# A change to a kernel

A Trainium2 kernel in raw Bass. Each change is traced through the code before it is run; then its result is given, and at the end why.

## The inputs

From the reference program:

~~~python
D_MODEL = 1024
BATCH = 1
SEQ = 512
DEPTH = 2
GRID_W = 64
CTX_LEN = 256
N_MIXERS = 4
N_PER_TYPE = tuple(len(range(m, DEPTH, N_MIXERS)) for m in range(N_MIXERS))
NORM_EPS = 1e-6
CHUNK = 64
HG_DK = 128
HG_HEADS = D_MODEL // HG_DK
HG_DV = D_MODEL // HG_HEADS
HG_WIDTH = HG_HEADS * HG_DK
AT_HD = 64
AT_HEADS = D_MODEL // AT_HD
AT_KV_HEADS = AT_HEADS // 4
AT_GROUP = AT_HEADS // AT_KV_HEADS
AT_Q_DIM = AT_HEADS * AT_HD
AT_KV_DIM = AT_KV_HEADS * AT_HD
AT_QKV_DIM = AT_Q_DIM + 2 * AT_KV_DIM
AT_WINDOW = 128
AT_BLOCK = 128
ROPE_BASE = 10000.0
AXIS_DIM = AT_HD // 2
RT_DK = 256
RT_HEADS = D_MODEL // RT_DK
RT_DV = 2 * RT_DK
RT_QK_DIM = RT_HEADS * RT_DK
RT_V_DIM = RT_HEADS * RT_DV
RT_IN_DIM = 2 * RT_QK_DIM + 2 * RT_V_DIM
RW_HEAD = 64
RW_HEADS = D_MODEL // RW_HEAD
RW_DECAY_LORA = max(32, int(round(1.8 * D_MODEL ** 0.5 / 32)) * 32)
RW_AAA_LORA = max(32, int(round(1.8 * D_MODEL ** 0.5 / 32)) * 32)
RW_GN_EPS = 64e-5
D_FF = 2816
F32 = jnp.float32
~~~

The reference program's inputs, by name, type and shape:

~~~text
x: float32 [1, 512, 1024]
c: float32 [1, 1024]
ctx: float32 [1, 256, 1024]
c_ctx: float32 [1024]
ada_w: float32 [2, 1024, 6144]
ada_b: float32 [2, 6144]
norm1_g: float32 [2, 1024]
norm2_g: float32 [2, 1024]
ffn_w_up: float32 [2, 1024, 5632]
ffn_conv_w: float32 [2, 3, 3, 2816]
ffn_conv_b: float32 [2, 2816]
ffn_w_down: float32 [2, 2816, 1024]
hg_w_in: float32 [1, 1024, 5120]
hg_lb_logits: float32 [3, 1024]
hg_norm_g: float32 [1, 128]
hg_w_out: float32 [1, 1024, 1024]
at_w_qkv: float32 [1, 1024, 1536]
at_b_qkv: float32 [1, 1536]
at_sink: float32 [1, 16]
at_w_out: float32 [1, 1024, 1024]
rt_w_in: float32 [0, 1024, 6144]
rt_decay_exp: float32 [0, 2, 4]
rt_w_out: float32 [0, 2048, 1024]
rw_mix: float32 [0, 6, 1024]
rw_w_rkv: float32 [0, 3, 1024, 1024]
rw_w0: float32 [0, 2, 1024]
rw_w1: float32 [0, 2, 1024, 64]
rw_w2: float32 [0, 2, 64, 1024]
rw_a0: float32 [0, 2, 1024]
rw_a1: float32 [0, 2, 1024, 64]
rw_a2: float32 [0, 2, 64, 1024]
rw_g1: float32 [0, 1024, 160]
rw_g2: float32 [0, 160, 1024]
rw_k_k: float32 [0, 1024]
rw_k_a: float32 [0, 1024]
rw_r_k: float32 [0, 16, 64]
rw_ln_w: float32 [0, 1024]
rw_ln_b: float32 [0, 1024]
rw_w_out: float32 [0, 1024, 1024]
final_norm_g: float32 [1024]
~~~

## The kernel

This version passes the check below. Parts that the changes do not touch are left out, as marked.

~~~python
from contextlib import ExitStack
import concourse.bass as bass
from concourse import mybir
F32 = mybir.dt.float32
F32R = mybir.dt.float32r
BF16 = mybir.dt.bfloat16
U8 = mybir.dt.uint8
ALU = mybir.AluOpType
ACT = mybir.ActivationFunctionType
AX = mybir.AxisListType
P = 128
D = 1024
KC = D // P
CTX, LAT = 256, 512
TOK = CTX + LAT
NCH = TOK // P
# ... lines 17 to 25 left out
FWD = list(range(NCH))
BWD = list(range(CCH - 1, -1, -1)) + list(range(NCH - 1, CCH - 1, -1))
# ... lines 28 to 30 left out
HG_HALVES = [(slice(HG0, 512), slice(0, 384)), (slice(512, HG1), slice(384, TOK))]
# ... lines 32 to 40 left out
NB = 3
AHEAD = 2
SH1, SC1, G1, SH2, SC2, G2 = range(6)
SMALL = {}
# ... lines 45 to 49 left out
NSMALL = _at
# ... lines 51 to 53 left out
    def add(self, n=1):
        self.n += n
        return self
# ... lines 57 to 64 left out
def trunk(nc, small_in, x_in, ada_in, w_in, ident_in, masks_in, rope_in, rot_in, tri_in, out):
    ctx = ExitStack()
    with ctx:
        def sb(name, shape, dt=F32, scope=ctx):
            return scope.enter_context(nc.sbuf_tensor(name, shape, dt))
        def sem(name):
            return ctx.enter_context(nc.semaphore(name))
        X = sb("X", [P, KC, TOK])
# ... lines 73 to 78 left out
        Y = sb("Y", [P, KC, TOK])
        with ExitStack() as s:
            WR = [sb(f"WR{i}", [P, KC, P], F32, s) for i in range(NB)]
        WL = [sb(f"WL{i}", [P, KC, P], F32R) for i in range(NB)]
        WH = [sb(f"WH{i}", [P, KC, P], F32R) for i in range(NB)]
# ... lines 84 to 88 left out
        ident = sb("ident", [P, P])
        ones = sb("ones", [P, 1])
        eps_t = sb("eps_t", [P, 1])
        sqrt_set = sb("sqrt_set", [P, 1])
        masks = sb("masks", [P, LEVELS + 1, P], U8)
        small = sb("small", [P, NSMALL])
# ... lines 95 to 101 left out
        std6 = sb("std6", [P, NCH])
        rstd6 = sb("rstd6", [P, NCH])
        cw = [sb(f"cw{i}", [P, 10]) for i in range(2)]
        def part(name):
            a, b = SMALL[name]
            return small[:, a:b]
# ... lines 108 to 117 left out
        with ExitStack() as s:
# ... lines 119 to 127 left out
            SF = sb("SF", [P, NCH - 1, P], F32, s)
            SB = sb("SB", [P, NCH - 1, P], F32, s)
# ... lines 130 to 137 left out
        with ExitStack() as s:
            KH = [sb(f"KH{i}", [P, TOK], F32R, s) for i in range(2)]
            KO = [sb(f"KO{i}", [P, TOK], F32R, s) for i in range(2)]
            QH = [sb(f"QH{i}", [P, 4, LAT], F32R, s) for i in range(2)]
            QO = [sb(f"QO{i}", [P, 4, LAT], F32R, s) for i in range(2)]
            AVT = sb("AVT", [P, TOK], F32, s)
            AV = [sb(f"AV{i}", [P, NCH, P], F32, s) for i in range(2)]
# ... lines 145 to 149 left out
            edge = sb("edge", [P, 9 * P], BF16, s)
            rot_sign = sb("rot_sign", [P, 1], F32, s)
            nsink = sb("nsink", [P, 16], F32, s)
            nmax = [sb(f"nmax{i}", [P, 1], F32, s) for i in range(4)]
            den = [sb(f"den{i}", [P, 1], F32, s) for i in range(4)]
            rden = [sb(f"rden{i}", [P, 1], F32, s) for i in range(4)]
        SLOT = [ctx.enter_context(nc.psum_tensor(f"slot{i}", [P, 1024], F32)) for i in range(2)]
        MA = ctx.enter_context(nc.psum_tensor("MA", [P, 1024], F32))
        MB = ctx.enter_context(nc.psum_tensor("MB", [P, 1024], F32))
        LAT_SLOTS = [t[:, a:a + LAT] for t in (SLOT[0], SLOT[1], MA) for a in (0, 512)]
        NS = len(LAT_SLOTS)
# ... lines 161 to 166 stand in the diff
        x_in_done = [sem(f"x_in_done{i}") for i in range(4)]
        ident_in_done, masks_in_done = sem("ident_in_done"), sem("masks_in_done")
        ada0_in = [sem(f"ada0_in{i}") for i in range(ADA_FIRST)]
        ada0_used = sem("ada0_used")
        w_in_done = [sem(f"w_in_done{i}") for i in range(NB)]
        piece_in = [sem(f"piece_in{i}") for i in range(4)]
        w_hi_done, w_split = sem("w_hi_done"), sem("w_split")
        tile_done = sem("tile_done")
        evacuated = [sem(f"evacuated{i}") for i in range(2)]
        slot_free = [sem(f"slot_free{i}") for i in range(NS)]
# ... lines 177 to 183 stand in the diff
        dve_step = sem("dve_step")
        gate_sig = sem("gate_sig")
        level_ready, scores_done, scores_read = sem("level_ready"), sem("scores_done"), sem("scores_read")
        keys_ready, keys_mixed = sem("keys_ready"), sem("keys_mixed")
        v_turned, v_ready = sem("v_turned"), sem("v_ready")
        kq_final, k_turned, kt_ready = sem("kq_final"), sem("k_turned"), sem("kt_ready")
        kv_done, states_ready = sem("kv_done"), sem("states_ready")
        early_hi, early_lo = sem("early_hi"), sem("early_lo")
        o_done, o_squared, o_evac, y_ready = sem("o_done"), sem("o_squared"), sem("o_evac"), sem("y_ready")
        conv_done, gelu_done, g_hi, g_lo = sem("conv_done"), sem("gelu_done"), sem("g_hi"), sem("g_lo")
        taps_ready = sem("taps_ready")
        rope_sum, rope_hi, roped = sem("rope_sum"), sem("rope_hi"), sem("roped")
        nsink_ready, edge_ready = sem("nsink_ready"), sem("edge_ready")
        at_scores, row_max, probs_ready, probs_scaled = sem("at_scores"), sem("row_max"), sem("probs_ready"), sem("probs_scaled")
        sink_col, rden_ready = sem("sink_col"), sem("rden_ready")
        p_turned, pt_ready, last_ready, pv_done, at_out = sem("p_turned"), sem("pt_ready"), sem("last_ready"), sem("pv_done"), sem("at_out")
        out_scaled, out_sent = sem("out_scaled"), sem("out_sent")
# ... lines 201 to 229 left out
        def spans(layer_tokens):
            lat = (slice(PL0, PE0), slice(CTX, TOK), 0)
            return [(slice(PC0, PL0), slice(0, CTX), 1), lat] if layer_tokens == TOK else [lat]
# ... lines 233 to 252 left out
        def _(sp):
            sp.dma_start(small[:, :], small_in).then_inc(small_in_done, 16)
            sp.dma_start(ident[:, :], ident_in).then_inc(ident_in_done, 16)
            for i in range(4):
                sp.dma_start(X[:, 2 * i:2 * i + 2, :], x_in[:, 2 * i:2 * i + 2, :]).then_inc(x_in_done[i], 16)
            for q in range(ADA_FIRST):
# ... lines 259 to 264 left out
                if q == 0:
                    for t in range(2):
                        sp.dma_start(WR[t][:, :, :], w_in[t]).then_inc(w_in_done[t], 16)
            sp.dma_start(WR[2][:, :, :], w_in[2]).then_inc(w_in_done[2], 16)
# ... lines 269 to 275 left out
            for t in range(NB, TILES):
                sp.wait_ge(tile_done, t - NB + 1)
                sp.dma_start(WR[t % NB][:, :, :], w_in[t]).then_inc(w_in_done[t % NB], 16)
# ... lines 279 to 285 left out
                    sp.dma_start(rotm[:, :], rot_in).then_inc(rope_done, 16)
                    sp.dma_start(tri[:, :, :], tri_in).then_inc(rope_done, 16)
            for c in range(KC):
                sp.wait_ge(out_scaled, c + 1)
                sp.dma_start(out[:, c, :], Y[:, c, CTX:TOK]).then_inc(out_sent, 16)
            sp.wait_ge(out_sent, 16 * KC)
        @block.gpsimd
        def _(pool):
            def split_heads():
                pool.wait_ge(tile_done, T_HGO)
                for h in range(HEADS - 1):
                    pool.wait_ge(y_ready, h + 1)
# ... lines 298 to 303 stand in the diff
                for u in range(len(UNITS)):
                    i, bi, r, part = UNITS[u]
                    hd, n = i * 8 + part * 4 + r, chunks(u)
                    if u >= NPB:
                        pool.wait_ge(p_turned, u - NPB + 1)
                    pool.tensor_scalar(PB[u % NPB][:, n * P:n * P + 1], nsink[:, hd:hd + 1], 1.0, 0.0, ALU.mult, ALU.add).then_inc(sink_col, 1)
                    if u >= 3:
                        scaled_probs(u - 3)
                for u in range(len(UNITS) - 3, len(UNITS)):
                    scaled_probs(u)
            def scaled_probs(u):
                n = chunks(u) * P
# ... lines 316 to 320 left out
        def _(pe):
            mm = nc.tensor.matmul
            turn = nc.tensor.transpose
            tile, rows, pieces, stats, sums, squares, parts = Tally(), Tally(), Tally(), Tally(), Tally(), Tally(), Tally()
            def chunk(c):
                return slice(PC0 + c * P, PC0 + (c + 1) * P)
            def begin_tile(s):
                assert tile.now() % 2 == s
                tile.add()
                pe.wait_ge(w_split, tile.now())
                if tile.some(2):
                    pe.wait_ge(evacuated[s], tile.half(2))
            def products(s, half, k, hi, lo, kn=KC, hg=False):
                po, to = HG_HALVES[half] if hg else spans(TOK)[half][:2]
                w = tile.now(1) if (tile.now(1)) % 2 == s else tile.now(2)
                mm(SLOT[s][:, po], WH[w % NB][:, k, :], hi[:, k, to], start=(k == 0), stop=False)
                mm(SLOT[s][:, po], WH[w % NB][:, k, :], lo[:, k, to], start=False, stop=False)
                last = mm(SLOT[s][:, po], WL[w % NB][:, k, :], hi[:, k, to], start=False, stop=(k == kn - 1))
                if half == 1 and k == kn - 1:
                    last.then_inc(tile_done, 1)
            def both_halves(s, k, hi, lo, kn=KC):
                w = tile.now(1) if (tile.now(1)) % 2 == s else tile.now(2)
                for part, (wt, x) in enumerate(((WH, hi), (WH, lo), (WL, hi))):
                    for po, to, _ in spans(TOK):
                        last = mm(SLOT[s][:, po], wt[w % NB][:, k, :], x[:, k, to], start=(k == 0 and part == 0), stop=(k == kn - 1 and part == 2))
# ... lines 346 to 381 left out
            def ada_turn():
# ... lines 383 to 385 left out
                turn(MB[:, 512:512 + P], ada_row(rows.now(1))[:, 0:P], ident[:, :]).then_inc(ada_turned, 1)
            def ada_products(src, k):
                for f in range(4):
                    c = 2 * k + f
                    for m in range(4):
                        last = mm(MB[32 * m:32 * m + 32, 0:P], silu_w[:, c, :], src(f)[:, m * P:(m + 1) * P], start=(c == 0), stop=(c == KC - 1))
# ... lines 392 to 409 left out
            def square_sums(first):
                sums.add(KC - 2)
                pe.wait_ge(sq_added, sums.now())
                for c in range(first, NCH):
                    mm(MA[:, c:c + 1], SSQ[:, c * P:(c + 1) * P], ones[:, :], start=(c == first), stop=False)
                squares.add(KC)
                pe.wait_ge(sq_ready, squares.now())
                for c in range(first, NCH):
                    last = mm(MA[:, c:c + 1], SQ[(KC - 1) % 2][:, c * P:(c + 1) * P], ones[:, :], start=False, stop=(c == NCH - 1))
                stats.add()
                last.then_inc(ss_ready, 1)
            def spread(first, dst=MB):
                pe.wait_ge(rstd_ready, stats.now())
# ... lines 423 to 431 stand in the diff
                pe.wait_ge(ada_ready, rows.now())
                square_sums(first)
                if more:
                    keep_busy(1)
                spread(first)
                if more:
# ... lines 438 to 444 stand in the diff
                for c in range(KC):
                    for m in range(4):
                        w = first_weights(q)[:, m // 2, c // 2, c % 2, (m % 2) * P:(m % 2) * P + P]
# ... lines 448 to 457 stand in the diff
                    level.add()
                    pe.wait_ge(level_ready, level.now())
                if n >= 0:
                    mixed.add()
                    pe.wait_ge(keys_mixed, mixed.now())
                if scored.some(0):
                    pe.wait_ge(scores_read, scored.now())
                scored.add()
                keys = KL[1] if n < 0 else KL[n % 2]
                w = P if scored.now() == 1 else 32 if n < 5 else 64
                for c in range(NCH):
                    for j in range(P // w):
# ... lines 470 to 477 left out
                        last = mm(MA[j * w:(j + 1) * w, PC0 + at:PC0 + at + w], keys[:, to:to + w], queries, start=True, stop=True)
                last.then_inc(scores_done, 1)
            def value_turn(b):
                for c in range(NCH):
                    last = turn(MB[:, chunk(c)], VT[:, c * P:(c + 1) * P], ident[:, :])
                last.then_inc(v_turned, 1)
            def key_value(b):
# ... lines 485 to 487 left out
                for plane, dst in ((0, MB), (1, MA)):
                    if dst is MA:
                        pe.wait_ge(scores_read, scored.now())
                    for c in range(NCH):
                        last = turn(dst[:, chunk(c)], KK[b][:, plane, c * P:(c + 1) * P], ident[:, :])
                    last.then_inc(k_turned, 1)
                for n, (kt, dst, order) in enumerate(((RF, MB, FWD), (RB, MA, BWD))):
                    pe.wait_ge(kt_ready, head.times(2, n - 1))
                    for c in order[:-1]:
                        t = slice(c * P, (c + 1) * P)
                        last = mm(dst[:, chunk(c)], kt[:, t], V[:, t], start=True, stop=True)
                    last.then_inc(kv_done, 1)
            def outputs(b):
                pe.wait_ge(states_ready, head.times(2, 0))
                for c in range(NCH):
                    t = slice(c * P, (c + 1) * P)
                    f, k = FWD.index(c), BWD.index(c)
                    last = mm(MB[:, chunk(c)], V[:, t], PS[:, t], start=True, stop=(f == 0 and k == 0))
                    if f > 0:
                        last = mm(MB[:, chunk(c)], SF[:, f - 1, :], QQ[b][:, FORE, t], start=False, stop=(k == 0))
                    if k > 0:
                        last = mm(MB[:, chunk(c)], SB[:, k - 1, :], QQ[b][:, BACK, t], start=False, stop=True)
                last.then_inc(o_done, 1)
            def head_sums():
                pe.wait_ge(o_squared, head.now())
                pe.wait_ge(o_evac, head.now())
                stats.add()
                w = TOK // 2
                for j in range(2):
                    last = mm(MB[32 * j:32 * j + 32, 0:w], ones[:, :].to_broadcast([P, 32]), RF[:, j * w:(j + 1) * w], start=True, stop=True)
                last.then_inc(ss_ready, 1)
            def head_spread():
                pe.wait_ge(rstd_ready, stats.now())
                w = TOK // 2
                for j in range(2):
                    rows32 = slice(32 * j, 32 * j + 32)
                    last = mm(MB[:, 512 - w + j * w:512 + j * w], ident[rows32, 32 * j:32 * j + 1].to_broadcast([32, P]), HEAD_RSTD[rows32, :], start=True, stop=True)
# ... lines 525 to 551 left out
                        ada_turn()
                for n in range(10):
                    if project:
                        s = (parity + n // 2) % 2
                        if n % 2 == 0:
                            begin_tile(s)
                        half_tile(s, n % 2, HH, HL, hg=True)
                    elif 2 <= n < HEADS + 1:
                        pe.wait_ge(early_lo, n - 1)
                        head_products(n - 2)
                    between(n)
            def head_products(k):
# ... lines 564 to 587 stand in the diff
            third_tile(TOK, hg=True)
            for j in range(3, 5):
                full_tile(j % 2, TOK, HH, HL, hg=True)
            head_step(0, 1, tail=False)
            for _ in range(3):
                head_step(1, 0)
                head_step(0, 1)
            for s in range(2):
                pe.wait_ge(evacuated[s], T_HGO // 2)
            for s in range(2):
                begin_tile(s)
            head_step(1, 0, project=False)
# ... lines 600 to 633 left out
            def value_turns(dst):
                for c in range(NCH):
                    last = turn(dst[:, chunk(c)], AVT[:, c * P:(c + 1) * P], ident[:, :])
                last.then_inc(v_turned, 1)
            def at_projections():
# ... lines 639 to 645 left out
                value_turns(MB)
# ... lines 647 to 649 left out
            def at_scores_of(k):
# ... lines 651 to 655 left out
                q = slice(bi * P, (bi + 1) * P)
                lat = slice(CTX + first * P, CTX + (first + n) * P)
                for po, to in ((slice(PC0, PL0), slice(0, CTX)), (slice(PL0, PL0 + n * P), lat)):
                    for e, (a, b) in enumerate(((QH, KH), (QH, KO), (QO, KH))):
                        for part, S in enumerate((MB, MA)):
                            hp = slice(64 * part, 64 * part + 64)
                            last = mm(S[:, po], a[i][hp, r, q], b[i][hp, to], start=(e == 0), stop=(e == 2))
                last.then_inc(at_scores, 2)
            def at_turn(u):
# ... lines 665 to 668 left out
                for c in range(4):
                    last = turn(SLOT[0][:, 512 * part + c * P:512 * part + (c + 1) * P], PB[u % NPB][:, c * P:(c + 1) * P], ident[:, :])
                if chunks(u) == 5:
# ... lines 672 to 674 left out
                    last = turn(SLOT[1][:, at:at + P], PB[u % NPB][:, 4 * P:5 * P], ident[:, :])
                last.then_inc(p_turned, 1)
            def at_values(v, cs):
# ... lines 678 to 686 left out
                for c in cs:
                    for part in range(2):
                        hp = slice(64 * part, 64 * part + 64)
                        probs = PT[v % 2][part][:, c, :, :] if c < 4 else PT5[v % 2][:, :, part, :]
                        last = mm(SLOT[1][hp, 512:1024], AV[i][:, at[c], hp], probs, start=(c == 0), stop=(c == n + 1))
                if cs[-1] == n + 1:
                    last.then_inc(pv_done, 1)
            def attention():
# ... lines 695 to 697 left out
                value_turns(SLOT[0])
# ... lines 699 to 718 left out
            def lat_begin():
                tile.add()
                pe.wait_ge(w_split, tile.now())
# ... lines 722 to 726 left out
            def lat_products(opened, k, kn, hi, lo):
                f, w = opened
                dst, t = LAT_SLOTS[f % NS], slice(CTX, TOK)
                mm(dst, WH[w % NB][:, k, :], hi[:, k, t], start=(k == 0), stop=False)
                mm(dst, WH[w % NB][:, k, :], lo[:, k, t], start=False, stop=False)
                last = mm(dst, WL[w % NB][:, k, :], hi[:, k, t], start=False, stop=(k == kn - 1))
# ... lines 733 to 767 left out
        def _(act):
            go = nc.scalar.activation
            tile, squares, norms, stats = Tally(), Tally(), Tally(), Tally()
            his, added = Tally(), Tally()
            high = Tally()
            def split_high(last):
                while high.now() <= min(last, TILES - 1):
                    t = high.now()
                    act.wait_ge(w_in_done[t % NB], 16 * (t // NB + 1))
                    go(WH[t % NB][:, :, :], WR[t % NB][:, :, :], ACT.Copy).then_inc(w_hi_done, 1)
# ... lines 778 to 783 left out
            go(sig_c[:, :, :], c_in, ACT.Sigmoid).then_inc(sig_ready, 1)
            act.wait_ge(lb_shifted, 1)
            go(lbt[:, 0:3, :], lbt[:, 0:3, :], ACT.Exp).then_inc(sig_ready, 1)
# ... lines 787 to 789 left out
            def head_std():
                stats.add()
                act.wait_ge(ss_ready, stats.now())
                go(HEAD_STD, MB[0:64, 0:TOK // 2], ACT.Sqrt, bias=eps_t[0:64, :], scale=1.0 / P).then_inc(std_ready, 1)
            def token_std(scale, first, src=MA):
                stats.add()
                act.wait_ge(ss_ready, stats.now())
                go(std6[:, first:NCH], src[:, first:NCH], ACT.Sqrt, bias=eps_t[:, :], scale=scale).then_inc(std_ready, 1)
            def square(c, t):
                if c >= 2:
                    act.wait_ge(sq_added, added.now() + max(1, c - 2))
                go(SQ[c % 2][:, t], X[:, c, t], ACT.Square).then_inc(sq_ready, 1)
            def norm_act(tokens, shift, tiles=None, ring=None):
                t = slice(TOK - tokens, TOK)
                for c in range(KC if tiles is not None else 0):
                    if c == 1:
                        go(sqrt_set[:, :], eps_t[:, :], ACT.Sqrt)
# ... lines 807 to 812 left out
                    square(c, t)
                added.add(KC - 2)
# ... lines 815 to 817 left out
                for c in range(KC):
# ... lines 819 to 822 left out
                    for _, to, v in spans(tokens):
                        last = go(HH[:, c, to], NT[c % 2][:, to], ACT.Identity, bias=ada[:, shift + c, v:v + 1])
                    last.then_inc(hi_ready, 1)
            def ada_copy():
                rows.add()
                act.wait_ge(pair_used, rows.times(2, -2 * ADA_FIRST))
                go(ada_row(rows.now(1))[:, 0:P], MB[:, 0:P], ACT.Copy).then_inc(ada_copied, 1)
            rows = Tally(ADA_FIRST)
            def mixer_hi(tokens, first=0):
                t = slice(TOK - tokens, TOK)
                for c in range(first, KC):
                    go(HH[:, c, t], Y[:, c, t], ACT.Copy).then_inc(hi_ready, 1)
            head = Tally()
            def decays(b, plane, s):
                next_tile()
                go(FD[b][:, plane, :], SLOT[s][:, HG0:HG1], ACT.Sigmoid)
                go(KK[b][:, 1 - plane, :], SLOT[s][:, HG0:HG1], ACT.Sigmoid, scale=-1.0).then_inc(evacuated[s], 1)
            def query(s, h):
                next_tile()
                go(Q[:, :], SLOT[s][:, HG0:HG1], ACT.Copy, scale=oml[:, h:h + 1]).then_inc(evacuated[s], 1)
            mixes, scores = Tally(), Tally()
            def mix_keys(b, n):
# ... lines 845 to 850 left out
                for plane in range(2):
                    k = KL[n % 2][:, :].rearrange("p (n two s) -> p n two s", two=2, s=s)[:, :, plane, :]
                    last = go(k, half(KK[b], plane, s, plane), ACT.Copy)
                last.then_inc(keys_mixed, 1)
            def values(s):
                next_tile()
                go(VT[:, :], SLOT[s][:, HG0:HG1], ACT.Copy).then_inc(evacuated[s], 1)
            def gate(s, h):
                next_tile()
                go(Y[:, h, :], SLOT[s][:, HG0:HG1], ACT.Sigmoid).then_inc(gate_sig, 1)
            def value_copy(b):
                act.wait_ge(v_turned, head.now())
                go(V[:, :], MB[:, PC0:PE0], ACT.Copy).then_inc(v_ready, 1)
            def key_copies():
                for n, (dst, src) in enumerate(((RF, MB), (RB, MA))):
                    act.wait_ge(k_turned, head.times(2, n - 1))
                    go(dst[:, :], src[:, PC0:PE0], ACT.Copy).then_inc(kt_ready, 1)
            def output_copies():
                act.wait_ge(o_done, head.now())
                go(RF[:, :], MB[:, PC0:PE0], ACT.Square).then_inc(o_squared, 1)
                go(V[:, :], MB[:, PC0:PE0], ACT.Copy, scale=hgn).then_inc(o_evac, 1)
# ... lines 872 to 892 left out
                mix_keys(b, 4)
                if project:
                    values(1 - s)
                mix_keys(b, 5)
                if project:
                    split_high(tile.now() + AHEAD)
                mix_keys(b, 6)
                scores.add()
                ada_copy()
                if project:
                    gate(s, h + 1)
# ... lines 904 to 911 stand in the diff
            def first_his(a, b):
                for c in range(a, b):
                    norms.add()
                    act.wait_ge(normed, norms.now())
                    for _, to, v in spans(TOK):
                        last = go(HH[:, c, to], NT[c % 2][:, to], ACT.Identity, bias=ada[:, SH1 * KC + c, v:v + 1])
                    last.then_inc(hi_ready, 1)
            token_std(1.0 / D, 0)
            row_copy(0)
            split_high(1)
            first_his(0, 2)
            row_copy(1)
            first_his(2, 3)
# ... lines 925 to 933 stand in the diff
            values(1)
            gate(0, 0)
            head_step(0, 1, 0, tail=False)
            for i in range(3):
                head_step(1, 0, i * 2 + 1)
                head_step(0, 1, i * 2 + 2)
            head_step(1, 0, 7, project=False)
            key_copies()
            output_copies()
            head_std()
            act.wait_ge(y_ready, HEADS)
            mixer_hi(TOK, HEADS - 1)
            tile.add(KC)
            def feed_forward(tokens):
                freed.add(2)
                def body(i, adds):
                    for b in range(2):
# ... lines 951 to 956 left out
                        go(lat[:, 1:1 + GRID_H, 1:1 + GRID_W], SLOT[0][:, PL0:PE0].rearrange("p (h w) -> p h w", w=GRID_W), ACT.Copy)
                        if tokens == TOK:
                            go(cx[:, 1:1 + CTX], SLOT[0][:, PC0:PL0], ACT.Copy)
                        t0 = TOK - tokens
                        go(ACC[b][:, t0:TOK], SLOT[0][:, PE0 - tokens:PE0], ACT.Identity, scale=cw[b][:, 4:5], bias=cw[b][:, 9:10]).then_inc(evacuated[0], 1)
# ... lines 962 to 966 left out
                        go(ACC[b][:, t0:TOK], ACC[b][:, t0:TOK], ACT.Gelu).then_inc(gelu_done, 1)
                        act.wait_ge(evacuated[1], tile.half())
                        go(GH[:, i * 2 + b:i * 2 + b + 1, t0:TOK].rearrange("p o t -> p (o t)"), ACC[b][:, t0:TOK], ACT.Copy).then_inc(g_hi, 1)
# ... lines 970 to 978 left out
            def lat_feed_forward():
                freed.add(2)
                lat = Tally()
                def spread_out(b):
# ... lines 983 to 992 left out
                    go(grid[:, 1:1 + GRID_H, 1:1 + GRID_W], u.rearrange("p (h w) -> p h w", w=GRID_W), ACT.Copy)
                    go(ACC[b][:, CTX:TOK], u, ACT.Identity, scale=cw[b][:, 4:5], bias=cw[b][:, 9:10]).then_inc(slot_free[f % NS], 1)
                    lat.add(2)
                    tile.add()
                def gate_chunk(i, b, back):
                    f = lat.now(1 + 2 * back)
                    act.wait_ge(conv_done, conv_n.now(back))
                    go(ACC[b][:, CTX:TOK], ACC[b][:, CTX:TOK], ACT.Gelu).then_inc(gelu_done, 1)
                    act.wait_ge(slot_free[f % NS], f // NS + 1)
                    go(GH[:, i, CTX:TOK], ACC[b][:, CTX:TOK], ACT.Copy).then_inc(g_hi, 1)
# ... lines 1003 to 1019 left out
            def raw(s, j):
# ... lines 1021 to 1025 left out
                go(RAW[n % 2][:, :], SLOT[s][:, PL0:PE0], ACT.Identity, bias=bqkv[:, j:j + 1]).then_inc(evacuated[s], 1)
            def rounded(i, j):
                act.wait_ge(rope_sum, 5 * i + j + 1)
                dst = KH[i][:, CTX:TOK] if j == 0 else QH[i][:, j - 1, :]
                go(dst, RAW[(5 * i + j) % 2][:, :], ACT.Copy).then_inc(rope_hi, 1)
            def value_copy_at(i, src):
                vals.add()
                act.wait_ge(v_turned, vals.now())
                go(AV[i][:, :, :], src[:, PC0:PE0].rearrange("p (c f) -> p c f", f=P), ACT.Copy).then_inc(v_ready, 1)
            def projected(i):
# ... lines 1036 to 1038 left out
                go(KX[:, :], SLOT[0][:, PC0:PL0], ACT.Identity, bias=bqkv[:, i * 6:i * 6 + 1])
                raw(0, i * 6)
                if i == 1:
                    value_copy_at(0, MB)
# ... lines 1043 to 1046 left out
                go(AVT[:, :], SLOT[1][:, PC0:PE0], ACT.Identity, bias=bqkv[:, i * 6 + 5:i * 6 + 6]).then_inc(evacuated[1], 1)
                rounded(i, 4)
            def at_exp(u):
# ... lines 1050 to 1052 left out
                go(PB[u % NPB][:, 0:n], PB[u % NPB][:, 0:n], ACT.Exp, scale=-1.0, bias=nmax[u % 4][:, :], accum_out=den[u % 4][:, :]).then_inc(probs_ready, 1)
            def at_copy(u):
# ... lines 1055 to 1059 left out
                go(PT[v % 2][part][:, :, r, :], SLOT[0][:, 512 * part:512 * part + 512].rearrange("p (c q) -> p c q", q=P), ACT.Copy).then_inc(pt_ready, 1)
            def attention():
                at_exp(0)
                at_exp(1)
                value_copy_at(1, SLOT[0])
# ... lines 1065 to 1081 left out
        def _(dve):
            tt, ts, stt, cp = nc.vector.tensor_tensor, nc.vector.tensor_scalar, nc.vector.scalar_tensor_tensor, nc.vector.tensor_copy
            tile, steps, rows, stats = Tally(), Tally(), Tally(), Tally()
            squares, added, his, spreads = Tally(), Tally(), Tally(), Tally()
            low = Tally()
            def split_low(last):
                while low.now() <= min(last, TILES - 1):
                    t = low.now()
                    dve.wait_ge(w_hi_done, t + 1)
                    tt(WL[t % NB][:, :, :], WR[t % NB][:, :, :], WH[t % NB][:, :, :].bitcast(F32), ALU.subtract).then_inc(w_split, 1)
                    low.add()
# ... lines 1093 to 1100 left out
            mark(nc.vector.memset(ones[:, :], 1.0))
            mark(nc.vector.memset(silu_w[:, :, :], 0.0))
            mark(nc.vector.memset(eps_t[:, :], EPS))
# ... lines 1104 to 1107 left out
            for n in range(3):
                last = tt(lbt[:, n, :], lb[:, n, :], lbt[:, 3, :], ALU.subtract)
# ... lines 1110 to 1119 left out
            def ada_add(j):
                dve.wait_ge(ada_turned, rows.now())
                tt(ada[:, j:j + 4, :], MB[:, 512:512 + P].rearrange("p (m x) -> p m x", x=32)[:, :, 0:2],
                   ada_b[:, j:j + 4].unsqueeze(2).to_broadcast([P, 4, 2]), ALU.add).then_inc(ada_ready, 1)
            def add_square(c, tokens):
                t = slice(TOK - tokens, TOK)
                if c == 0 or c == KC - 1:
                    return
                dve.wait_ge(sq_ready, squares.now() + c + 1)
                if c > 1:
                    dve.wait_ge(sq_added, added.now())
                added.add()
                tt(SSQ[:, t], SQ[0][:, t] if c == 1 else SSQ[:, t], SQ[c % 2][:, t], ALU.add).then_inc(sq_added, 1)
            def head_rstd():
                stats.add()
                dve.wait_ge(std_ready, stats.now())
                nc.vector.reciprocal(HEAD_RSTD, HEAD_STD).then_inc(rstd_ready, 1)
            def token_rstd(first):
# ... lines 1138 to 1147 stand in the diff
                    rows.add()
                    dve.wait_ge(ada_turned, rows.now())
                    made = ada[:, 0:2 * KC, :].rearrange("p (f c) v -> p f c v", f=2)[:, :, 2 * q:2 * q + 2, :]
                    bias = ada_b[:, 0:2 * KC].rearrange("p (f c) -> p f c", f=2)[:, :, 2 * q:2 * q + 2]
                    turned = MB[:, 512:512 + P].rearrange("p (f c x) -> p f c x", f=2, c=2)[:, :, :, 0:2]
                    tt(made, turned, bias.unsqueeze(3).to_broadcast([P, 2, 2, 2]), ALU.add).then_inc(ada_ready, 1)
                    dve.wait_ge(ada_ready, rows.now())
                    a = 2 * q
                    link(stt(coef[:, a:a + 2, :], ada[:, SC1 * KC + a:SC1 * KC + a + 2, :], 1.0,
                             norm_g[0][:, 0, a:a + 2].unsqueeze(2).to_broadcast([P, 2, 2]), ALU.add, ALU.mult))
                def scaled(c):
                    if c >= 2:
                        dve.wait_ge(lo_ready, c - 1)
                    for po, to, v in spans(TOK):
                        last = stt(NT[c % 2][:, to], X[:, c, to], coef[:, c, v:v + 1], MA[:, po], ALU.mult, ALU.mult)
                    last.then_inc(normed, 1)
                def low(c):
                    his.add()
                    dve.wait_ge(hi_ready, his.now())
                    for _, to, v in spans(TOK):
                        last = stt(HL[:, c, to], NT[c % 2][:, to], ada[:, SH1 * KC + c, v:v + 1], HH[:, c, to].bitcast(F32), ALU.add, ALU.subtract)
                    last.then_inc(lo_ready, 1)
# ... lines 1170 to 1179 stand in the diff
                scaled(3)
                low(2)
                low(3)
                quarter(2)
# ... lines 1184 to 1196 stand in the diff
                if scale is not None:
                    dve.wait_ge(ada_ready, rows.now())
                    link(stt(coef[:, :, :], ada[:, scale:scale + KC, :], 1.0, gain.unsqueeze(2).to_broadcast([P, KC, 2]), ALU.add, ALU.mult))
                token_rstd((TOK - tokens) // P)
                dve.wait_ge(rstd_spread, stats.now())
                if scale is None:
                    for c in range(KC):
                        stt(Y[:, c, t], X[:, c, t], gain[:, c:c + 1], MB[:, PL0:PE0], ALU.mult, ALU.mult).then_inc(out_scaled, 1)
                    return
                lows = his.now()
                def scaled(c):
                    if c >= 2:
                        dve.wait_ge(lo_ready, lows + c - 1)
                    for po, to, v in spans(tokens):
                        last = stt(NT[c % 2][:, to], X[:, c, to], coef[:, c, v:v + 1], MB[:, po], ALU.mult, ALU.mult)
                    last.then_inc(normed, 1)
                def low(c):
                    his.add()
                    dve.wait_ge(hi_ready, his.now())
                    for _, to, v in spans(tokens):
                        last = stt(HL[:, c, to], NT[c % 2][:, to], ada[:, shift + c, v:v + 1], HH[:, c, to].bitcast(F32), ALU.add, ALU.subtract)
                    last.then_inc(lo_ready, 1)
                scaled(0)
                for c in range(KC):
                    if c + 1 < KC:
                        scaled(c + 1)
                    low(c)
                    if c == 5:
                        split_low(tile.now() + AHEAD)
            def mixer_lo(tokens, first=0):
                t = slice(TOK - tokens, TOK)
                for c in range(first, KC):
                    his.add()
                    dve.wait_ge(hi_ready, his.now())
                    tt(HL[:, c, t], Y[:, c, t], HH[:, c, t].bitcast(F32), ALU.subtract).then_inc(lo_ready, 1)
            def residual(tokens, gate):
                for c in range(KC):
                    split_low(tile.now() + AHEAD)
                    tile.add()
                    dve.wait_ge(tile_done, tile.now())
                    for po, to, v in spans(tokens):
                        last = stt(X[:, c, to], SLOT[c % 2][:, po], ada[:, gate + c, v:v + 1], X[:, c, to], ALU.mult, ALU.add)
                    last.then_inc(evacuated[c % 2], 1)
            def last_residual(tokens, gate):
                for c in range(KC):
                    split_low(tile.now() + AHEAD)
                    tile.add()
                    dve.wait_ge(tile_done, tile.now())
                    for po, to, v in spans(tokens):
                        last = stt(X[:, c, to], SLOT[c % 2][:, po], ada[:, gate + c, v:v + 1], X[:, c, to], ALU.mult, ALU.add)
                    last.then_inc(evacuated[c % 2], 1)
                    if c > 0:
                        add_square(c - 1, tokens)
                add_square(KC - 1, tokens)
# ... lines 1251 to 1294 left out
            def take(n):
# ... lines 1296 to 1299 left out
                for c in range(2):
                    t = slice(c * TOK // 2, (c + 1) * TOK // 2)
                    last = nc.vector.copy_predicated(
                        PS[:, t].rearrange("p (c t) -> p c t", t=P), masks[:, n:n + 1, :].to_broadcast([P, NCH // 2, P]),
                        MA[:, PC0 + t.start:PC0 + t.stop].rearrange("p (c t) -> p c t", t=P))
                last.then_inc(scores_read, 1)
            def states(b):
                settle()
                for n, (st, plane, src, order) in enumerate(((SF, FORE, MB, FWD), (SB, BACK, MA, BWD))):
                    dve.wait_ge(kv_done, head.times(2, n - 1))
                    for j, c in enumerate(order[:-1]):
# ... lines 1311 to 1315 left out
                        if j < NCH - 2:
                            link(ins)
                    ins.then_inc(states_ready, 1)
            def head_out(h):
                dve.wait_ge(rstd_spread, stats.now())
                link(tt(V[:, :], V[:, :], MB[:, HG0:HG1], ALU.mult))
                y = Y[:, h:h + 1, :].rearrange("p o t -> p (o t)")
                tt(y, y, V[:, :], ALU.mult).then_inc(y_ready, 1)
            def gate(s, h):
                dve.wait_ge(gate_sig, gates.add().now())
                y = Y[:, h:h + 1, :].rearrange("p o t -> p (o t)")
                tt(y, y, SLOT[s][:, HG0:HG1], ALU.mult).then_inc(evacuated[s], 1)
            gates = Tally()
            def head_step(b, parity, h, j0, tail=True, project=True):
# ... lines 1330 to 1332 left out
                if project:
                    split_low(first + 2)
# ... lines 1335 to 1341 left out
                for n in range(LEVELS):
# ... lines 1343 to 1348 left out
                    if project and n in (0, 2, 3, 4):
                        split_low(first + (3 if n == 0 else n + 2))
# ... lines 1351 to 1358 left out
            split_low(6)
# ... lines 1360 to 1373 left out
            def feed_forward(tokens):
# ... lines 1375 to 1379 left out
                def body(i, adds, col=None):
                    for b in range(2):
                        split_low(tile.now() + AHEAD)
# ... lines 1383 to 1390 left out
                        for j, k in enumerate(taps):
# ... lines 1392 to 1394 left out
                            if j == 4:
                                split_low(tile.now() + AHEAD)
# ... lines 1397 to 1405 left out
                        tt(ACC[b][:, t0:TOK], ACC[b][:, t0:TOK], SLOT[1][:, PE0 - tokens:PE0], ALU.mult).then_inc(evacuated[1], 1)
# ... lines 1407 to 1410 left out
                        tt(GL[:, i * 2 + b:i * 2 + b + 1, t0:TOK].rearrange("p o t -> p (o t)"), ACC[b][:, t0:TOK],
                           GH[:, i * 2 + b:i * 2 + b + 1, t0:TOK].rearrange("p o t -> p (o t)").bitcast(F32), ALU.subtract).then_inc(g_lo, 1)
# ... lines 1413 to 1426 left out
            def lat_feed_forward():
# ... lines 1428 to 1435 left out
                def gate_low(i, b, back):
                    dve.wait_ge(g_hi, conv_n.now(back))
                    tt(GL[:, i, CTX:TOK], ACC[b][:, CTX:TOK], GH[:, i, CTX:TOK].bitcast(F32), ALU.subtract).then_inc(g_lo, 1)
                def convolve(n, i, n0):
                    b = i % 2
                    split_low(tile.now() + AHEAD)
# ... lines 1442 to 1450 left out
                    for j, k in enumerate(taps):
# ... lines 1452 to 1457 left out
                        if j == 4:
                            split_low(tile.now() - 1 + AHEAD)
# ... lines 1460 to 1465 left out
                def lat_residual(last):
                    for c in range(KC):
                        split_low(tile.now() + AHEAD)
# ... lines 1469 to 1472 left out
                        stt(X[:, c, CTX:TOK], LAT_SLOTS[f % NS], ada[:, 48 + G2 * KC + c, 0:1], X[:, c, CTX:TOK],
                            ALU.mult, ALU.add).then_inc(slot_free[f % NS], 1)
                        if last and c > 0:
                            add_square(c - 1, LAT)
                    if last:
                        add_square(KC - 1, LAT)
# ... lines 1479 to 1492 left out
            mark(nc.vector.tensor_reduce(rot_sign[:, :], rotm[:, :], AX.X, ALU.add))
# ... lines 1494 to 1508 left out
            def rope_low(n):
# ... lines 1510 to 1512 left out
                tt(lo, RAW[n % 2][:, :], hi.bitcast(F32), ALU.subtract).then_inc(roped, 1)
            def projected(i):
# ... lines 1515 to 1517 left out
                mark(tt(KO[i][:, 0:CTX], KX[:, :], KH[i][:, 0:CTX].bitcast(F32), ALU.subtract))
                settle()
                split_low(first + 3)
                rope_low(5 * i)
                for j in range(1, 5):
                    rope_sums(5 * i + j)
                    split_low(first + j + 3)
# ... lines 1525 to 1529 left out
            def masked_max(u):
# ... lines 1531 to 1537 left out
                nc.vector.tensor_tensor_reduce(PB[u % NPB][:, 0:n * P], (MB, MA)[part][:, PC0:PC0 + n * P], edges(bi), -AT_SCALE,
# ... lines 1539 to 1544 left out
            def fifth_copy(u):
# ... lines 1546 to 1549 left out
                cp(PT5[v % 2][:, r - 1:r + 1, :, :], SLOT[1][:, 0:512].rearrange("p (r h q) -> p r h q", r=2, h=2)).then_inc(last_ready, 1)
            def at_evac(v):
                i, bi, _, _ = UNITS[8 * v]
                dve.wait_ge(pv_done, v + 1)
                cp(Y[:, i * 4:i * 4 + 4, CTX + bi * P:CTX + (bi + 1) * P], SLOT[1][:, 512:1024].rearrange("p (r q) -> p r q", q=P)).then_inc(at_out, 1)
# ... lines 1555 to 1577 left out
def kernel(**inputs):
# ... lines 1579 to 1629 left out
    small = np.concatenate([packed[n].astype(f, copy=False) for n in SMALL], axis=1)
    assert small.shape[1] == NSMALL
# ... lines 1632 to 1649 left out
    arrays = {
        "small": small, "x": x, "ada": ada, "w": w, "ident": np.eye(P, dtype=f), "masks": masks.reshape(P, -1),
# ... lines 1652 to 1661 left out
~~~

## The check

Each version is built for the chip and then run in the instruction-level simulator with its race detector on. The run must end, and the outputs must be finite and agree with the reference within bounds. A version can fail by a data race, a semaphore race, a deadlock, NaN or inf, wrong values, a read of memory that it has not written, or a refusal by the build. The simulator fills memory that was never written with NaN and refuses most reads of bytes that still belong to an earlier tile. The race detector takes semaphore waits and drains, with what follows from them, as order. Queue order serves between TensorE's matmuls and transposes, except in the row-tile case below; on another engine it does not order a compute instruction's write after an earlier compute instruction's read, whatever the distance. It also counts as data races, when nothing orders them, two engines on one PSUM bank and 32-partition quadrant, reads included; two matmuls from different row tiles of one tiling mode into one bank and quadrant; and two Pool instructions in which different Q7 cores both read or both write the same 16 partitions, the cores being counted from each operand's start partition. A wait on an engine's compute instruction covers its earlier compute instructions. Most reads of SBUF or PSUM bytes last written under another tensor's name are refused, padding included.

## Change 1, to the kernel above

~~~diff
--- before.py
+++ after.py
@@ -161,6 +161,7 @@
         mask_stage = Y[:, 6:8, :].rearrange("p c t -> p (c t)")[:, 0:(LEVELS + 1) * P]
         SQ = [Y[:, 0, :], Y[:, 1, :]]
         SSQ = Y[:, 2, :]
+        SQ4 = [Y[:, i, :] for i in (0, 1, 2, 5)]
         NT = [Y[:, 3, :], Y[:, 4, :]]
         HEAD_STD, HEAD_RSTD = RF[0:64, 0:TOK // 2], RF[0:64, TOK // 2:TOK]
         small_in_done, rope_done = sem("small_in_done"), sem("rope_done")
@@ -177,7 +178,7 @@
         pair_used = sem("pair_used")
         sig_ready, silu_ready, lb_shifted = sem("sig_ready"), sem("silu_ready"), sem("lb_shifted")
         ada_copied, ada_turned, ada_ready = sem("ada_copied"), sem("ada_turned"), sem("ada_ready")
-        sq_ready, sq_added = sem("sq_ready"), sem("sq_added")
+        sq_ready, sq_added, sq_summed = sem("sq_ready"), sem("sq_added"), sem("sq_summed")
         ss_ready, std_ready = sem("ss_ready"), sem("std_ready")
         rstd_ready, rstd_spread = sem("rstd_ready"), sem("rstd_spread")
         normed, hi_ready, lo_ready = sem("normed"), sem("hi_ready"), sem("lo_ready")
@@ -298,6 +299,10 @@
                     pool.tensor_scalar(HH[:, h, :], Y[:, h, :], 1.0, 0.0, ALU.mult, ALU.add).then_inc(early_hi, 1)
                     pool.wait_ge(early_hi, h + 1)
                     pool.tensor_tensor(HL[:, h, :], Y[:, h, :], HH[:, h, :].bitcast(F32), ALU.subtract).then_inc(early_lo, 1)
+            def weights_low(t):
+                pool.wait_ge(w_hi_done, t + 1)
+                pool.tensor_tensor(WL[t % NB][:, :, :], WR[t % NB][:, :, :], WH[t % NB][:, :, :].bitcast(F32), ALU.subtract).then_inc(w_split, 1)
+            weights_low(0)
             split_heads()
             def sink_columns():
                 pool.wait_ge(nsink_ready, 1)
@@ -423,9 +428,9 @@
                 for c in range(first, NCH):
                     last = turn(dst[:, chunk(c)], rstd6[:, c:c + 1].to_broadcast([P, P]), ident[:, :])
                 last.then_inc(rstd_spread, 1)
-            def keep_busy(n):
+            def keep_busy(n, dst=MA[:, 512:768]):
                 for _ in range(n):
-                    mm(MA[:, 512:768], ident[:, :], small[:, 0:256], start=True, stop=True)
+                    mm(dst, ident[:, :], small[:, 0:256], start=True, stop=True)
             def norm_pe(first, more=True):
                 if more:
                     keep_busy(6)
@@ -438,7 +443,8 @@
                     keep_busy(7)
             pe.wait_ge(small_in_done, 16)
             pe.wait_ge(ident_in_done, 16)
-            keep_busy(12)
+            REST = SLOT[1][:, 512:768]
+            keep_busy(7, REST)
             pe.wait_ge(silu_ready, 1)
             def ada_first(q):
                 pe.wait_ge(ada0_in[q], 64)
@@ -448,10 +454,22 @@
                         last = mm(MB[32 * m:32 * m + 32, 0:P], silu_w[:, c, :], w, start=(c == 0), stop=(c == KC - 1))
                 last.then_inc(ada0_used, 1)
                 rows.add()
-            square_sums(0)
+            squares.add(KC)
+            for k in range(KC):
+                pe.wait_ge(sq_ready, k + 1)
+                for c in range(NCH):
+                    last = mm(MA[:, c:c + 1], SQ4[k % 4][:, c * P:(c + 1) * P], ones[:, :], start=(k == 0 and c == 0), stop=(k == KC - 1 and c == NCH - 1))
+                last.then_inc(sq_summed if k < KC - 1 else ss_ready, 1)
+                if k < KC - 1:
+                    keep_busy(1, REST)
+            stats.add()
+            keep_busy(3, REST)
+            spread(0, MA)
+            keep_busy(8, REST)
             ada_first(0)
+            keep_busy(1, REST)
             ada_turn()
-            spread(0, MA)
+            keep_busy(7, REST)
             level, head, scored, mixed = Tally(), Tally(), Tally(), Tally()
             def level_scores(b, n):
                 if n != 0:
@@ -564,24 +582,27 @@
                 for s in range(2):
                     for half in range(2):
                         products(s, half, k, HH, HL)
-            def first_steps(k):
+            def first_steps(k, slots=(0, 1)):
                 pe.wait_ge(lo_ready, k + 1)
-                for s in range(2):
+                for s in slots:
                     if k == 0:
                         begin_tile(s)
                     for part in range(2):
                         products(s, part, k, HH, HL, hg=True)
             first_steps(0)
             ada_first(1)
+            first_steps(1, (0,))
             ada_turn()
-            first_steps(1)
+            first_steps(1, (1,))
             ada_first(2)
-            first_steps(2)
+            first_steps(2, (0,))
             ada_turn()
+            first_steps(2, (1,))
             first_steps(3)
             ada_first(3)
-            first_steps(4)
+            first_steps(4, (0,))
             ada_turn()
+            first_steps(4, (1,))
             for k in range(5, KC):
                 first_steps(k)
             parts.add(KC)
@@ -904,8 +925,11 @@
             for c in range(KC):
                 if c % 2 == 0:
                     act.wait_ge(x_in_done[c // 2], 16)
-                square(c, slice(0, TOK))
-            added.add(KC - 2)
+                if c >= 4:
+                    act.wait_ge(sq_summed, c - 3)
+                go(SQ4[c % 4], X[:, c, :], ACT.Square).then_inc(sq_ready, 1)
+                if c == 1:
+                    go(sqrt_set[:, :], eps_t[:, :], ACT.Sqrt)
             def row_copy(g):
                 act.wait_ge(ada0_used, g + 1)
                 go(ada_row(g)[:, 0:P], MB[:, 0:P], ACT.Copy).then_inc(ada_copied, 1)
@@ -925,9 +949,8 @@
             row_copy(2)
             first_his(3, 5)
             row_copy(3)
-            first_his(5, 6)
+            first_his(5, KC)
             split_high(2)
-            first_his(6, KC)
             decays(0, FORE, 0)
             decays(0, BACK, 1)
             query(0, 0)
@@ -1138,10 +1161,11 @@
                 stats.add()
                 dve.wait_ge(std_ready, stats.now())
                 nc.vector.reciprocal(rstd6[:, first:NCH], std6[:, first:NCH]).then_inc(rstd_ready, 1)
-            dve.wait_ge(ident_in_done, 16)
-            for c in range(KC):
-                add_square(c, TOK)
             token_rstd(0)
+            def first_low():
+                low.add()
+                dve.wait_ge(w_split, 1)
+                split_low(1)
             def first_norm():
                 squares.add(KC)
                 def quarter(q):
@@ -1170,10 +1194,9 @@
                 quarter(0)
                 dve.wait_ge(rstd_spread, stats.now())
                 scaled(0)
-                split_low(0)
                 scaled(1)
                 low(0)
-                split_low(1)
+                first_low()
                 low(1)
                 quarter(1)
                 scaled(2)
@@ -1184,13 +1207,13 @@
                 scaled(4)
                 scaled(5)
                 low(4)
-                split_low(2)
                 low(5)
                 quarter(3)
                 scaled(6)
                 scaled(7)
                 low(6)
                 low(7)
+                split_low(2)
             def norm_dve(tokens, gain, scale, shift):
                 t = slice(TOK - tokens, TOK)
                 squares.add(KC)
~~~

### Trace

1. The diff, hunk by hunk.
 - `SQ4` names Y planes 0, 1, 2, 5.
 - New semaphore `sq_summed`.
 - Pool gains `weights_low(0)` before `split_heads()`: reads WR[0], WH[0], writes WL[0], increments `w_split`.
 - `keep_busy` takes `dst`; `REST` is SLOT[1][:, 512:768], the second bank of SLOT[1]; 12 fillers become 7.
 - PE sums eight square planes straight into MA[:, 0:6]; `spread(0, MA)` moves before `ada_first(0)`.
 - `first_steps` gets `slots`; steps 1, 2 and 4 are split around `ada_turn`.
 - ACT squares into a four-deep ring, with an early `sqrt_set`; `added.add` goes.
 - ACT's `split_high(2)` moves after `first_his(5, KC)`.
 - DVE loses the `ident_in_done` wait and the first `add_square` loop, and gains `first_low`.
 - DVE's `split_low` calls are rearranged, the last after `low(7)`.

2. Ring of squares. ACT: `if c >= 4: act.wait_ge(sq_summed, c - 3)`. PE: wait `sq_ready >= k+1`, six matmuls from `SQ4[k % 4]`, then `sq_summed` for k = 0..6 and `ss_ready` for k = 7. At c=4 ACT overwrites plane 0 after `sq_summed` 1, that is after k=0. At c=5 it needs 2, and at c=7 it needs 4, after k=3 read plane 5. PE needs only squares 0..3 to reach 4. There is neither a cycle nor an unprotected overwrite.

3. Do the planes collide? `NT` is Y3 and Y4, and `mask_stage` is Y6 and Y7. Plane 5 lies in neither. Other users of Y5 before the first gate are not among the printed lines. The gates that later write Y wait on products that follow these PE reads.

4. Accumulation. `start=(k == 0 and c == 0)` clears the has_written bits of MA's first bank, all 128 partitions. The matmuls for c=1..5 at k=0 find clear bits and overwrite; k=1..7 add. The Trainium skill's PSUM page says first_mm clears a whole bank, so would a filler between the k steps spoil the sum? Those fillers go to `REST`, in SLOT[1], another bank. The old default destination was MA's second bank, also separate. The sums hold.

5. Who makes `ones` visible to PE, now that `sq_added` is not awaited? DVE's `mark(nc.vector.memset(ones...))` and the `eps_t` memset precede the `lbt` subtraction. ACT waits `lb_shifted` before its Exp, and all squares follow. The increment of `lb_shifted` is on an unprinted line; its name and the Exp on `lbt` place it at or after those subtractions. PE's wait on `sq_ready` inherits that order. The early Sqrt reads `eps_t` behind the same wait and writes `sqrt_set`, which nothing printed reads. `ident` and `small` are awaited by PE directly.

6. Statistics chain. ACT `token_std` waits `ss_ready` 1 and reads MA[:, 0:6]. DVE waits `std_ready`, then raises `rstd_ready`. PE did `stats.add()`, so `spread(0, MA)` waits for 1 and writes MA only after ACT's read has ended. ACT and PE do not meet on the bank. DVE reads the spread in MA after `rstd_spread`; PE meanwhile writes MB and the SLOTs, and its fillers go to SLOT[1].

7. Lost waits on DVE. X arrives by DMA, and ACT waits every `x_in_done` before its squares. DVE's first X read in `scaled(0)` follows `rstd_spread`, which follows `ss_ready` and all eight `sq_ready`. PE waited `ident_in_done` ahead of that, so the removed DVE wait is implied too.

8. Counters. `sq_added` now gets nothing in the first norm. PE `sums`, ACT `added` and DVE `added` all start the second norm at 0: ACT c=2 waits for 1, PE waits for 6, and DVE makes 6. `sq_ready` still has 8; PE does `squares.add(KC)` explicitly and DVE in `first_norm`, so the next waits begin from 8. They agree.

9. `w_split` now has two incrementing engines. Can a wait be met by the wrong one? Pool gives the first after `w_hi_done` 1. DVE `first_low` does `low.add()`, waits `w_split` 1, then `split_low(1)` runs t=1 with `w_hi_done` 2 and gives the second. DVE cannot increment before Pool, so PE's waits for 1 and 2 each have one meaning. `first_low` stands outside `first_norm`, so `low` is the Tally and not the nested function.

10. Pool's operands. WR's scope closes before WL is allocated, so WL[0] may lie over WR[0]. ACT's read of WR[0] ends before `w_hi_done` 1. Pool's subtraction is then elementwise in place, reading WR as DMA wrote it under its own name. A tensor_tensor with F32R output and a bitcast input in SBUF is the form that `HL` already uses; PSUM is not touched. Each core keeps its 16 partitions. The reload waits `tile_done` 1, after PE waited `w_split`; DVE's later write of WL[0] comes through `w_in_done` and `w_hi_done` 4. Every overwrite is ordered.

11. `REST` and SLOT[1]. The last filler precedes `first_steps(0)` on PE; `products(1, 1, 0, ...)` reopens that bank with start=True. Nobody else reads SLOT[1] until tile 1 is done. No garbage enters the tile.

12. Tile bookkeeping. After `first_steps(0)` PE's tile is 2. For slot 0, `tile.now(1)`=1 is odd, so w = `tile.now(2)` = 0; for slot 1, w=1. Splitting (0,) and (1,) does not change this. `tile_done` comes only at k=7, slot 0 then slot 1.

13. Deadlock, first trip. PE spreads, runs `ada_first(0)`, and `ada_turn` waits for `row_copy(0)`. ACT's copy waits `ada0_used` 1, already issued ahead. DVE `quarter(0)` gets the turn, then `scaled(0)`, `scaled(1)`, `low(0)`. ACT's `split_high(1)` precedes `first_his(0, 2)`, so Pool and `first_low` proceed, then `low(1)`. PE `first_steps(0)` has `w_split` 2 and `lo_ready` 1.

14. Middle trips. PE `ada_first(1)`, then slot 0 of step 1 needs `lo_ready` 2; `low(1)` precedes `quarter(1)`, so no cycle. Step 2 slot 0 needs `lo_ready` 3: `low(2)` needs `hi_ready` 3 from `first_his(2, 3)`, before `row_copy(2)`. The turn for quarter 2 follows. Step 3 needs `low(3)`, with hi 4 from `first_his(3, 5)`; `low(3)` precedes `quarter(2)`.

15. Last trip. Step 4 slot 0 needs `lo_ready` 5. `low(4)` comes after `scaled(4)` and `scaled(5)`, needs hi 5, and precedes `quarter(3)`. ACT `row_copy(3)` has `ada0_used` 4 from `ada_first(3)`. `low(5)` gets hi 6 from `first_his(5, KC)`. Then `quarter(3)` takes turn 4, and `split_low(2)` takes `w_hi_done` 3 from ACT, which waits on none of DVE's later work. Tile 2 starts only after this.

16. MB banks. `ada_first(g)` writes bank 0 after the previous `ada_turn`, which depends on ACT's copy; the printed part of `ada_turn` omits its wait lines, and they are unchanged. Turn 2 writes bank 1 after `lo_ready` 2, beyond DVE's `quarter(0)` read. Turn 3 follows `lo_ready` 3, beyond `quarter(1)`. Turn 4 follows `lo_ready` 5, beyond `quarter(2)`. The split steps leave this order intact.

17. Weighing. No fault was found. The riskiest new access is Pool's write of WL[0] with an increment shared with DVE; `dve.wait_ge(w_split, 1)` before `split_low(1)` closes it. The residue is an unprinted user of Y5. The forecast is a pass.

Verdict before the run: it passes the check (chance of passing: 87 in 100).

### Result

The version passed the check. It also gave the right result on a Trainium2 chip.

## Why change 1 passed

A near version failed with a data race:

~~~text
PsumBankConflict: PSUM bank conflict (core 0): DVE READ(MB) and the earlier PE WRITE(MB) both use PSUM bank 7, partitions 0-31, and nothing orders them: the earlier instruction is PE instruction #120 and engine DVE is only synchronized with PE instructions through #113.
Prior Instruction I-1077 :  PE Matmult out=[dt.float32@MB_set+768:[[1024, 128], [1, 256]]] in=[dt.float32@small_set:[[655, 128], [1, 256]], dt.float32@ident_set:[[128, 128], [1, 128]]] start_tensor_calc=True stop_tensor_calc=True tile_size=(128, 128) tile_position=(0, 0) 
[cut]
~~~

From that version to this one:

~~~diff
--- before.py
+++ after.py
@@ -444,5 +444,5 @@
             pe.wait_ge(small_in_done, 16)
             pe.wait_ge(ident_in_done, 16)
-            REST = MB[:, 768:1024]
+            REST = SLOT[1][:, 512:768]
             keep_busy(7, REST)
             pe.wait_ge(silu_ready, 1)
~~~

The easiest place to break is the filler target. `keep_busy(7, REST)` now follows `ada_turn()`, which writes `MB[:, 512:512 + P]` and raises `ada_turned`. That wakes DVE's `quarter(0)`, which reads `MB[:, 512:512 + P]` through `turned`. PE does not wait for that read to end before it issues the fillers.

With `REST = MB[:, 768:1024]` the columns are disjoint but the bank is the same. The message reports `DVE READ(MB)` against `PE WRITE(MB)` in bank 7, the write being at `MB_set+768`. DVE is synchronized through PE #113 and the write is #120. Counting PE's matmuls and transposes from the first filler (7, 48 with 7 between, 3, 6, 8, 32, 1) gives 112, so #113 is the turn and #120 the last of the seven fillers.

`REST = SLOT[1][:, 512:768]` moves them to a bank of another PSUM tensor. DVE and ACT do not read it until tile 1 is done, and `products(1, 1, 0, ...)` reopens it in PE order with `start=True`. It also keeps fillers off MA, whose first bank holds the open square sums and whose spread DVE reads.

The deciding rule is that two engines may not touch one PSUM bank and 32-partition quadrant unordered, whatever the columns. It comes from the check's text and the message. The Trainium skill's PSUM page agrees and calls it a hardware error. The near version on a chip: not run.

The trace in hindsight. The forecast was right. Step 11 decided it, with "Nobody else reads SLOT[1] until tile 1 is done"; step 6 had already placed the fillers in SLOT[1]. Step 16 put the turns in MB's second bank and ordered later turns behind `quarter`, but did not say that fillers there would race the `quarter` read. Step 17 ranked Pool's write of WL[0] as riskiest, while the near version broke at the filler bank.



Steps 3, 5, 13 and 16 rested partly on left-out lines: other users of Y5, the increment of `lb_shifted`, and the waits inside `ada_turn`. The pass settles these for the simulator's check.

To carry over. When filler matmuls are moved or retargeted, list every PSUM read or write that another engine may have open at each new call and compare PSUM bank and quadrant, not columns. A filler right after a signalling write runs beside the reader it woke.
